# A change to a kernel

A Trainium2 kernel in raw Bass. Each change is traced through the code before it is run; then its result is given, and at the end why.

## The inputs

From the reference program:

~~~python
D_MODEL = 2048
BATCH = 1
SEQ = 256
DEPTH = 1
DEC_BATCH = 8
DEC_SEQ = 4
PAST_LEN = 256
PAGE_SIZE = 128
D_MIX = D_MODEL
CONV_CH = D_MIX // 2
CONV_W = 31
N_HEADS = 8
HEAD_DIM = (D_MIX - CONV_CH) // N_HEADS
ATT_W = N_HEADS * HEAD_DIM
ROT_DIM = HEAD_DIM // 4
ROPE_THETA = 500000.0
WINDOWS = (128, 512, 2048)
DILATIONS = (1, 4, 16)
Q_BLOCK = 128
WIN_MAX = max(WINDOWS)
ATT_SCALE = HEAD_DIM ** -0.5
IN_COLS = 2 * CONV_CH + 3 * ATT_W
N_ADA = 6
PEER_HEADS = 8
PEER_NKEYS = 128
PEER_DK = 128
PEER_TOPK = 16
N_EXPERTS = PEER_NKEYS * PEER_NKEYS
TOK_BLOCK = 128
EPS = 1e-6
kernel_name = 'hymba_conformer_dilated_peer_decode_step'
_drawn_inputs = setup_inputs
def setup_inputs(seed: int = 0) -> dict:
    key = jax.random.key(seed)
    ks = jax.random.split(key, 24)
    def nrm(k, shape, scale):
        return jax.random.normal(k, shape, jnp.float32) * scale
    lw = min(WIN_MAX, PAST_LEN)
    return {
        'x_prompt': nrm(ks[0], (BATCH, SEQ, D_MODEL), 1.0),
        'x_sample': nrm(ks[1], (DEC_BATCH, DEC_SEQ, D_MODEL), 1.0),
        'cache_k': nrm(ks[2], (DEPTH, DEC_BATCH, lw, N_HEADS, HEAD_DIM), 1.0),
        'cache_v': nrm(ks[3], (DEPTH, DEC_BATCH, lw, N_HEADS, HEAD_DIM), 1.0),
        'state_conv': nrm(ks[4], (DEPTH, DEC_BATCH, CONV_W - 1, CONV_CH), 0.5),
        'c_prompt': nrm(ks[5], (BATCH, D_MODEL), 1.0),
        'c_sample': nrm(ks[6], (DEC_BATCH, D_MODEL), 1.0),
        'w_ada': nrm(ks[7], (DEPTH, D_MODEL, N_ADA * D_MODEL), 0.1 * D_MODEL ** -0.5),
        'b_ada': nrm(ks[8], (DEPTH, N_ADA * D_MODEL), 0.01),
        'norm1_g': 1.0 + nrm(ks[9], (DEPTH, D_MODEL), 0.02),
        'w_in': nrm(ks[10], (DEPTH, D_MODEL, IN_COLS), D_MODEL ** -0.5),
        'conv_w': nrm(ks[11], (DEPTH, CONV_W, CONV_CH), CONV_W ** -0.5),
        'conv_b': nrm(ks[12], (DEPTH, CONV_CH), 0.01),
        'conv_ln_g': 1.0 + nrm(ks[13], (DEPTH, CONV_CH), 0.02),
        'conv_ln_b': nrm(ks[14], (DEPTH, CONV_CH), 0.01),
        'attn_out_g': 1.0 + nrm(ks[15], (DEPTH, N_HEADS, HEAD_DIM), 0.02),
        'w_out': nrm(ks[16], (DEPTH, D_MIX, D_MODEL), D_MIX ** -0.5),
        'norm2_g': 1.0 + nrm(ks[17], (DEPTH, D_MODEL), 0.02),
        'peer_wq': nrm(ks[18], (DEPTH, D_MODEL, PEER_HEADS * 2 * PEER_DK), D_MODEL ** -0.5),
        'peer_keys': nrm(ks[19], (DEPTH, PEER_HEADS, 2, PEER_NKEYS, PEER_DK), PEER_DK ** -0.5),
        'peer_u': nrm(ks[20], (DEPTH, N_EXPERTS, D_MODEL), D_MODEL ** -0.5),
        'peer_v': nrm(ks[21], (DEPTH, N_EXPERTS, D_MODEL), PEER_HEADS ** -0.5),
        'final_g': 1.0 + nrm(ks[22], (D_MODEL,), 0.02),
    }
def setup_inputs(seed=0):
    import zlib
    import numpy as np
    out = dict(_drawn_inputs(seed))
    spreads = {}
    factors = {'conv_b': 3.907,
     'conv_ln_g': 25.892,
     'conv_ln_b': 52.957,
     'final_g': 22.194,
     'attn_out_g': 18.397,
     'norm2_g': 14.639}
    for name, (base, spread) in spreads.items():
        noise = np.random.default_rng([zlib.crc32(name.encode()), seed]).standard_normal(out[name].shape)
        drawn = base * np.exp(spread * noise) if base else spread * noise
        out[name] = jnp.asarray(drawn.astype(out[name].dtype))
    for name, factor in factors.items():
        out[name] = (out[name] * factor).astype(out[name].dtype)
    return out
~~~

## The kernel

This version passes the check below. Parts that the changes do not touch are left out, as marked.

~~~python
from contextlib import ExitStack
import concourse.bass as bass
from concourse import mybir
F32 = mybir.dt.float32
F32R = mybir.dt.float32r
U32 = mybir.dt.uint32
ALU = mybir.AluOpType
ACT = mybir.ActivationFunctionType
AX_X = mybir.AxisListType.X
P = 128
D = 2048
KC = D // P
SEQ = 256
DB, DS = 8, 4
TS = DB * DS
T = SEQ + TS
NC = 1 + DB
PAST = 256
CONV_W = 31
HIST = CONV_W - 1
CT = 8
GW_P = HIST + SEQ
GW_S = HIST + DS
GW = GW_P + DB * GW_S
H = 8
E = 128
# ... lines 27 to 29 left out
N_ADA = 6
TOPK = 16
NK = 128
HALF = NK // 2
TB = 32
TBLKS = T // TB
CHUNK = 4
CHUNKS = HALF // CHUNK
NEG = -3.0e38
UNIT = 1024
TOK_TILES = ((0, 128), (128, 128), (256, 32))
ADA_TILES = N_ADA * D // 512
ADA_FIRST = 8
ADA_MIXER = 12
Q_GLU = 2 * ADA_FIRST
Q_QKV = Q_GLU + CT
Q_ADA_MIXER = Q_QKV + 12
Q_OUT = Q_ADA_MIXER + 2 * ADA_MIXER
Q_ADA_LAST = Q_OUT + KC // 2
Q_WQ = Q_ADA_LAST + 2 * (ADA_TILES - ADA_FIRST - ADA_MIXER)
Q_PEER = Q_WQ + KC // 2
# ... lines 51 to 58 stand in the diff
V_CW = 80
V_ADA = V_CW + CT * CONV_W
V_N = V_ADA + N_ADA * KC
# ... lines 62 to 66 left out
def layer_kernel(nc, xT_d, cT_d, glu0_d, w_ada_d, w_in_d, w_out_d, w_q_d, keys_d, u_d, v_d, ck_d, cv_d,
# ... lines 68 to 71 left out
    def at(name, shape, dt, offset):
        return nc.alloc_sbuf_tensor_at(name, shape, dt, offset=offset)
# ... lines 74 to 81 left out
    hi = [sb(f"hi{s}", [P, UNIT], F32R) for s in range(4)]
    lo = [sb(f"lo{s}", [P, UNIT], F32R) for s in range(4)]
    act_hi_at = base[0]
# ... lines 85 to 89 left out
    mods = sb("mods", [P, N_ADA * KC, NC])
# ... lines 91 to 93 left out
    m_a1 = sb("m_a1", [P, KC, NC])
    m_a2 = sb("m_a2", [P, KC, NC])
    m_g2 = sb("m_g2", [P, KC, NC])
    m_g5 = sb("m_g5", [P, KC, NC])
    tmp_s = sb("tmp_s", [P, 2, TS])
    small = sb("small", [P, 64])
    cT = sb("cT", [P, KC, NC])
    c_split = sb("c_split", [P, KC, 2 * NC], F32R)
    ada_row = [sb(f"ada_row{b}", [2 * NC, 512]) for b in range(2)]
    zone = base[0]
    glu = at("glu", [P, CT, GW], F32, zone)
    cache = [at(f"cache{s}", [P, UNIT], F32, zone + 4096 * s) for s in range(4)]
    conv_y = at("conv_y", [P, CT, T], F32, zone + 17920)
    qkvT = at("qkvT", [P, 3 * H, T], F32, zone + 27136)
    v_tok = at("v_tok", [P, 3, H * E], F32, zone + 54784)
# ... lines 109 to 123 stand in the diff
    qpT = at("qpT", [P, KC, T], F32, zone)
    s_tm = at("s_tm", [P, 2 * H, NK], F32, zone + 18432)
    s_work = at("s_work", [P, 2 * H, NK], F32, zone + 45568)
# ... lines 127 to 155 left out
    ident, ones = consts[:, K_ID:K_ID + P], consts[:, K_ONE:K_ONE + P]
    iota = consts[:, K_IOTA:K_IOTA + NK]
    with ExitStack() as ctx:
        def sem(name):
            return ctx.enter_context(nc.semaphore(name))
        zb = ctx.enter_context(nc.psum_tensor("zb", [P, 4, 512], F32))
        vb = ctx.enter_context(nc.psum_tensor("vb", [P, 4, 512], F32))
        raw_in = [sem(f"raw_in{s}") for s in range(4)]
        cache_in = [sem(f"cache_in{s}") for s in range(4)]
        hi_ready = sem("hi_ready")
        lo_ready = sem("lo_ready")
        unit_used = sem("unit_used")
# ... lines 168 to 177 left out
        row_copied = sem("row_copied")
        row_turned = sem("row_turned")
        mods_ready = sem("mods_ready")
# ... lines 181 to 194 left out
        conv_done = sem("conv_done")
        prod_step = sem("prod_step")
        conv_s_done = sem("conv_s_done")
        hist_out = sem("hist_out")
# ... lines 199 to 203 left out
        ln_sqsum = sem("ln_sqsum")
# ... lines 205 to 208 left out
        cache_used = sem("cache_used")
        score_ready = sem("score_ready")
        masked = sem("masked")
        neg_max = sem("neg_max")
        exp_done = sem("exp_done")
# ... lines 214 to 221 stand in the diff
        o_sum = sem("o_sum")
        o_normed = sem("o_normed")
        x1_step = sem("x1_step")
# ... lines 225 to 257 left out
        def load(sp, q, s, dst_src):
            sp.wait_ge(lo_ready, 4 * q + s + 1)
            sp.dma_start(raw[s][:, :] if dst_src[0] is None else dst_src[0], dst_src[1]).then_inc(raw_in[s], 16)
        def split_hi(act, q, s):
            act.wait_ge(raw_in[s], 16 * q + 16)
            act.wait_ge(unit_used, 4 * q + s + 1)
            act.activation(hi[s][:, :], raw[s][:, :], ACT.Copy).then_inc(hi_ready, 1)
        def split_lo(dve, q, s):
            dve.wait_ge(hi_ready, 4 * q + s + 1)
            dve.tensor_tensor(lo[s][:, :], raw[s][:, :], hi[s][:, :].bitcast(F32), ALU.subtract) \
                .then_inc(lo_ready, 1)
        def project(pe, q, parity, tile=None):
            for s in range(4):
# ... lines 271 to 273 left out
                pe.wait_ge(lo_ready, 4 * q + s + 5)
# ... lines 275 to 280 left out
                last.then_inc(unit_used, 1)
# ... lines 282 to 317 left out
        def _(pool):
            pool.wait_ge(vecs_in, 16)
            pool.wait_ge(mods_ready, ADA_FIRST + 2)
            with pool.Fori(0, CT) as ct:
# ... lines 322 to 325 left out
                taps = bass.AP(taps.tensor, taps.offset, [list(taps.ap[0]), [0, DB], [0, DS], [1, CONV_W]])
                out = prod[:, :, :].rearrange("p (b s) w -> p b s w", b=DB)
                pool.tensor_tensor(out, window, taps, ALU.mult).then_inc(prod_step, 1)
                for k, n in enumerate((16, 8, 4, 2)):
# ... lines 330 to 334 left out
                pool.tensor_tensor(conv_y[:, bass.ds(ct, 1), SEQ:T].rearrange("p c t -> p t c"), prod[:, :, 0:1],
                                   prod[:, :, 1:2], ALU.add).then_inc(conv_s_done, 1)
                pool.wait_ge(conv_s_done, ct + 1)
            pool.dma_start(convp_out, glu[:, :, SEQ:GW_P]).then_inc(hist_out, 16)
            for ct in range(CT):
                src = glu[:, ct, GW_P:GW].rearrange("p (b w) -> p b w", b=DB)[:, :, DS:GW_S]
                pool.dma_start(convs_out[:, ct], src).then_inc(hist_out, 16)
            pool.wait_ge(qkv_evac, KV_PAIRS)
# ... lines 343 to 348 stand in the diff
            pool.dma_start(spill_d, xT[:, :, :].rearrange("p k t -> p (k t)")).then_inc(spilled, 16)
            for b in range(2):
                pool.wait_ge(g2_out[b], 16 * ((TBLKS + 1 - b) // 2))
            pool.memset(acc[:, :, :], 0.0).then_inc(acc_zero, 1)
            with pool.Fori(0, CHUNKS) as c:
# ... lines 354 to 366 left out
        def _(act):
            def quad_hi(q):
                for s in range(4):
                    split_hi(act, q, s)
            eps = consts[:, K_EPS:K_EPS + 1]
            def root(total, n, ready, k):
                act.wait_ge(ready, k)
                act.activation(rs[:, :], total, ACT.Sqrt, bias=eps, scale=1.0 / n).then_inc(root_ready, 1)
            for dst, src, arrived in ((cT[:, :, :], cT_d, c_in), (xT[:, :, :], xT_d, x_in),
                                      (consts[:, :], consts_d, consts_in), (vecs[:, :], vecs_d, vecs_in),
                                      (glu[:, :, :], glu0_d, glu0_in), (masks[:, :], masks_d, masks_in)):
                act.dma_start(dst, src).then_inc(arrived, 16)
            act.sem_inc(z_free, 4)
            act.sem_inc(row_copied, 2)
# ... lines 381 to 383 left out
            act.activation(cT[:, :, :], cT[:, :, :], ACT.Silu).then_inc(silu_done, 1)
            act.wait_ge(x_in, 16)
            act.activation(sq[:, :, :], xT[:, :, :], ACT.Square).then_inc(sq_ready, 1)
# ... lines 387 to 400 stand in the diff
            with act.Fori(0, CT // 2) as m:
                for b in range(2):
                    j = 2 * m + b
                    quad_hi(Q_GLU + 1 + j)
                    act.wait_ge(glu_ready, j + 1)
                    act.activation(sig[:, :], zb[:, 2 * b + 1, 0:T], ACT.Sigmoid).then_inc(sig_ready, 1)
            with act.Fori(0, 2) as m:
                for k in range(6):
                    j = 6 * m + k
                    quad_hi(Q_QKV + 1 + j)
                    pair = zb[:, 2 * (k % 2):2 * (k % 2) + 2, 0:T]
                    act.activation(qkvT[:, bass.ds(2 * j, 2), :], pair, ACT.Copy).then_inc(qkv_evac, 1)
            act.wait_ge(rope_done, 5)
            for g in range(6):
                n = TOK_TILES[g // 2][1]
                act.wait_ge(v_turned, g + 1)
                act.activation(v_tok[0:n, g // 2, 512 * (g % 2):512 * (g % 2) + 512], vb[0:n, g % 4, :], ACT.Copy) \
                    .then_inc(v_copied, 1)
# ... lines 419 to 437 stand in the diff
                for lo_c, hi_c, c in JOB_COLS[sample]:
# ... lines 439 to 464 stand in the diff
                                   vb[:, 3, 256:384].rearrange("p (h t) -> p h t", h=4), ACT.Copy) \
# ... lines 466 to 471 stand in the diff
            act.activation(sq_head[:, 0:4, :], zb[:, :, 0:T], ACT.Sqrt, bias=eps, scale=1.0 / E)
            act.activation(sq_head[:, 4:8, :], vb[:, :, 0:T], ACT.Sqrt, bias=eps, scale=1.0 / E) \
                .then_inc(root_ready, 1)
            act.wait_ge(ln_z, 1)
            for ct in range(CT):
# ... lines 477 to 481 left out
            act.activation(act_hi[:, 0:CT, :], conv_y[:, :, :], ACT.Copy).then_inc(h_hi, 1)
            act.wait_ge(o_normed, 1)
            act.activation(act_hi[:, CT:KC, :], oT, ACT.Copy).then_inc(h_hi, 1)
            with act.Fori(0, KC // 2) as j:
                quad_hi(Q_OUT + 1 + j)
# ... lines 487 to 495 stand in the diff
            with act.Fori(0, KC // 4) as m:
                for b in range(2):
                    quad_hi(Q_WQ + 1 + 2 * m + b)
                    act.activation(qpT[:, bass.ds(4 * m + 2 * b, 2), :], zb[:, 2 * b:2 * b + 2, 0:T], ACT.Copy) \
                        .then_inc(qp_copied, 1)
            def score_copy(tt):
# ... lines 502 to 505 left out
                act.activation(s_tm[0:n, :, :].rearrange("p (b k) d -> p b (k d)", b=4), vb[0:n, :, :], ACT.Copy) \
# ... lines 507 to 512 left out
            for tt, (t0, n) in enumerate(TOK_TILES):
# ... lines 514 to 520 left out
            def gate_block(blk, b, first):
                if not first:
                    act.wait_ge(g2_out[b], 8 * blk - 8 * b)
                for k in range(4):
# ... lines 525 to 527 left out
                    for half, out in enumerate((G[:, :, bass.ds(blk, 1), :, 8 * k:8 * k + 8]
                                                .rearrange("p c b e t -> p t (c b) e"),
                                                stage[b][:, :, :, 8 * k:8 * k + 8].rearrange("p c e t -> p t c e"))):
                        src = rows[:, :, HALF * half:HALF * (half + 1)].rearrange("p t (c e) -> p t c e", e=CHUNK)
# ... lines 532 to 543 left out
            def gelu(pair, b):
                act.wait_ge(w_ready, pair + 1)
                act.activation(gl[b][:, :, :], zb[:, 2 * b:2 * b + 2, 0:T], ACT.Gelu).then_inc(gelu_done, 1)
# ... lines 547 to 552 left out
            with act.Fori(0, (PAIRS - 2) // 2) as m:
# ... lines 554 to 558 left out
            root(zb[:, 0, 0:T], D, stat_ready, 3)
        @block.tensor
        def _(pe):
            pe.sem_inc(unit_used, 4)
            pe.sem_inc(row_turned, 2)
            pe.sem_inc(g_ready, 2)
            def channel_sum(out, src, chunks, done):
                for k in range(chunks):
                    last = pe.matmul(out, ones, src[:, k, :], start=(k == 0), stop=(k == chunks - 1))
                last.then_inc(done, 1)
            pe.wait_ge(consts_in, 16)
            pe.wait_ge(sq_ready, 1)
# ... lines 571 to 598 stand in the diff
                    project(pe, Q_GLU + 2 * m + b, b, 2 * (2 * m + b))
            with pe.Fori(0, 6) as m:
                for b in range(2):
                    project(pe, Q_QKV + 2 * m + b, b, 2 * CT + 2 * (2 * m + b))
            pe.wait_ge(masks_in, 16)
            with pe.Fori(0, 4) as i:
                pe.wait_ge(qkv_evac, 2 * i + 2)
                pe.wait_ge(rope_done, i + 1)
                for t in range(4):
                    last = pe.matmul(vb[:, t, 0:T], masks[0:ROT, M_PERM:M_PERM + P],
                                     qkvT[0:ROT, 4 * i + t, :], start=True, stop=True)
# ... lines 610 to 612 left out
            for g in range(6):
# ... lines 614 to 616 left out
                for h in range(4):
                    last = pe.transpose(vb[0:n, g % 4, P * h:P * h + P],
                                        qkvT[:, 2 * H + 4 * (g % 2) + h, t0:t0 + n], ident)
                last.then_inc(v_turned, 1)
# ... lines 621 to 658 stand in the diff
                if n:
                    pe.wait_ge(pT_ready, n)
                pe.transpose(vb[:, 2, 0:128], ex[n % 2][:, 0:128], ident)
                pe.transpose(vb[:, 2, 128:256], ex[n % 2][:, 128:256], ident)
                if sample:
                    last = pe.transpose(vb[0:TS, 2, 256:384], ex[n % 2][:, 256:288], ident)
# ... lines 665 to 709 stand in the diff
                bank = (zb if h < 4 else vb)[:, h % 4, 0:T]
                last = pe.matmul(bank, ones, sq_at[:, h, :], start=True, stop=True)
            last.then_inc(o_sum, 1)
            pe.wait_ge(h_split, 2)
            with pe.Fori(0, KC // 4) as m:
                for b in range(2):
# ... lines 716 to 724 stand in the diff
                for b in range(2):
                    project(pe, Q_WQ + 2 * m + b, b, 2 * (CT + 12 + KC // 2) + 2 * (2 * m + b))
            def key_scores(tt):
# ... lines 728 to 730 left out
                for hp in range(2 * H):
                    last = pe.matmul(vb[0:n, hp // 4, P * (hp % 4):P * (hp % 4) + P], qpT[:, hp, t0:t0 + n],
# ... lines 733 to 737 left out
            for tt, (t0, n) in enumerate(TOK_TILES):
# ... lines 739 to 754 left out
            def mix_experts(i, b, q):
                pe.wait_ge(w_ready, i + 3)
                for s in range(4):
                    pe.wait_ge(lo_ready, 4 * q + s + 5)
# ... lines 759 to 769 left out
                    last.then_inc(unit_used, 1)
# ... lines 771 to 785 left out
        def _(dve):
# ... lines 787 to 792 left out
            def quad_lo(q):
                for s in range(4):
                    split_lo(dve, q, s)
# ... lines 796 to 802 left out
            def modulate(op, by):
                mark(dve.tensor_tensor(hF[:, :, 0:SEQ], hF[:, :, 0:SEQ], by[:, :, 0:1].to_broadcast([P, KC, SEQ]), op))
                view = hF[:, :, SEQ:T].rearrange("p k (b s) -> p k b s", b=DB)
                return dve.tensor_tensor(view, view, by[:, :, 1:NC].unsqueeze(3).to_broadcast([P, KC, DB, DS]), op)
            def part_lo(k0, k1, src):
                return dve.tensor_tensor(act_lo[:, k0:k1, :], src, act_hi[:, k0:k1, :].bitcast(F32), ALU.subtract)
            dve.sem_inc(lo_ready, 4)
            dve.sem_inc(mods_ready, 2)
# ... lines 811 to 816 left out
            dve.tensor_copy(c_split[:, :, 0:NC], cT[:, :, :]).then_inc(c_ready, 1)
            dve.wait_ge(c_ready, 1)
            dve.tensor_tensor(c_split[:, :, NC:2 * NC], cT[:, :, :], c_split[:, :, 0:NC].bitcast(F32), ALU.subtract) \
                .then_inc(c_ready, 1)
            dve.wait_ge(x_in, 16)
            inverse_rms(1)
# ... lines 823 to 839 stand in the diff
            def scale_rows(out, i, g):
                mark(dve.scalar_tensor_tensor(out[:, :, :], mod(i), 1.0,
                                              vecs[:, g:g + KC].unsqueeze(2).to_broadcast([P, KC, NC]),
# ... lines 843 to 853 left out
            with dve.Fori(0, CT // 2) as m:
                for b in range(2):
                    j = 2 * m + b
                    quad_lo(Q_GLU + 1 + j)
                    dve.wait_ge(sig_ready, j + 1)
                    row = glu[:, bass.ds(j, 1), :]
                    dve.tensor_tensor(row[:, :, HIST:GW_P], zb[:, 2 * b:2 * b + 1, 0:SEQ],
                                      sig[:, 0:SEQ].unsqueeze(1), ALU.mult).then_inc(z_half, 1)
# ... lines 862 to 867 left out
            dve.wait_ge(z_half, CT)
# ... lines 869 to 886 left out
            dve.wait_ge(conv_s_done, CT)
            dve.tensor_tensor(conv_y[:, :, SEQ:T], conv_y[:, :, SEQ:T],
                              vecs[:, V_CB:V_CB + CT].unsqueeze(2).to_broadcast([P, CT, TS]), ALU.add) \
                .then_inc(conv_done, 1)
            dve.wait_ge(masks_in, 16)
            cos, sin = (over(masks[0:ROT, c:c + T], 4) for c in (M_RC, M_RS))
            with dve.Fori(0, 4) as i:
                rows = qkvT[0:ROT, bass.ds(4 * i, 4), :]
                dve.wait_ge(rope_perm, i + 1)
                dve.tensor_tensor(r_t[:, :, :], vb[0:ROT, :, 0:T], sin, ALU.mult).then_inc(rope_step, 1)
# ... lines 897 to 904 left out
            def front(n):
                sample = JOBS[n][1]
# ... lines 907 to 909 left out
                dve.wait_ge(score_ready, n + 1)
                dve.scalar_tensor_tensor(sc[n % 2][:, 0:width], vb[:, n % 2, 0:width], SCALE,
                                         masks[:, neg:neg + width], ALU.mult, ALU.add).then_inc(masked, 1)
                dve.wait_ge(masked, n + 1)
# ... lines 914 to 917 left out
            def back(n):
                sample = JOBS[n][1]
                cnt = M_CS if sample else M_CP
                dve.wait_ge(exp_done, n + 1)
                for c0, c1, c in JOB_COLS[sample]:
                    col = small[:, 6 * n + c + 2:6 * n + c + 3]
                    mark(dve.tensor_tensor_reduce(ex[n % 2][:, c0:c1], ex[n % 2][:, c0:c1],
                                                  masks[:, cnt + c0:cnt + c1], 1.0, 0.0, ALU.mult, ALU.add, col))
                settle()
                for c0, c1, c in JOB_COLS[sample]:
                    mark(dve.reciprocal(small[:, 6 * n + c + 4:6 * n + c + 5], small[:, 6 * n + c + 2:6 * n + c + 3]))
                settle()
                for c0, c1, c in JOB_COLS[sample]:
                    last = dve.tensor_scalar(ex[n % 2][:, c0:c1], ex[n % 2][:, c0:c1],
                                             small[:, 6 * n + c + 4:6 * n + c + 5], None, ALU.mult)
                last.then_inc(prob_ready, 1)
# ... lines 934 to 945 stand in the diff
            dve.wait_ge(root_ready, 3)
            mark(dve.reciprocal(sq_head[:, :, :], sq_head[:, :, :]))
# ... lines 948 to 953 left out
            part_lo(0, CT, conv_y[:, :, :])
            dve.wait_ge(h_hi, 3)
            dve.wait_ge(o_normed, 1)
            part_lo(CT, KC, oT).then_inc(h_split, 1)
            with dve.Fori(0, KC // 4) as m:
                for b in range(2):
                    j = 2 * m + b
                    quad_lo(Q_OUT + 1 + j)
                    dve.wait_ge(unit_used, 4 * (Q_OUT + j) + 8)
                    for t in range(2):
                        gate = m_g2[:, bass.ds(2 * j + t, 1), 0]
                        x = xT[:, bass.ds(2 * j + t, 1), 0:SEQ]
                        dve.scalar_tensor_tensor(x, zb[:, 2 * b + t:2 * b + t + 1, 0:SEQ], gate, x, ALU.mult, ALU.add)
                    dve.wait_ge(x1_tile, j + 1)
                    for t in range(2):
                        gate = m_g2[:, bass.ds(2 * j + t, 1), 1:NC].rearrange("p k b -> p (k b)")
                        last = dve.tensor_tensor(tmp_s[:, t, :].rearrange("p (b s) -> p b s", b=DB),
                                                 zb[:, 2 * b + t, SEQ:T].rearrange("p (b s) -> p b s", b=DB),
                                                 gate.unsqueeze(2).to_broadcast([P, DB, DS]), ALU.mult)
# ... lines 973 to 975 left out
                    x = xT[:, bass.ds(2 * j, 2), SEQ:T]
# ... lines 977 to 979 left out
            inverse_rms(4)
            times_rms()
# ... lines 982 to 990 stand in the diff
            dve.wait_ge(mods_ready, ADA_TILES + 2)
            gate_rows(m_g5, 5)
            with dve.Fori(0, KC // 2) as j:
                quad_lo(Q_WQ + 1 + j)
                dve.wait_ge(qp_copied, j + 1)
                dve.sem_inc(z_free, 2)
            for tt, (t0, n) in enumerate(TOK_TILES):
# ... lines 998 to 1085 left out
            def add_sums(pair, q, s, q_next):
                for d in range(2):
                    if d == 0:
                        dve.wait_ge(vb_ready, 4 * pair + s + 1)
                    else:
                        if s and q_next is not None:
                            split_lo(dve, q_next, s - 1)
                        dve.wait_ge(unit_used, 4 * q + s + 5)
                    out = acc[:, 4 * s + 2 * d:4 * s + 2 * d + 2, :]
                    dve.tensor_tensor(out, out, vb[:, 2 * d:2 * d + 2, 0:T], ALU.add).then_inc(vb_free, 2)
# ... lines 1096 to 1132 left out
def kernel(**a):
# ... lines 1134 to 1152 left out
    for at, v in ((V_G1, a["norm1_g"]), (V_G2, a["norm2_g"]), (V_GF, a["final_g"]), (V_LNG, a["conv_ln_g"]),
                  (V_LNB, a["conv_ln_b"]), (V_CB, a["conv_b"]), (V_AG, a["attn_out_g"]), (V_ADA, a["b_ada"])):
# ... lines 1155 to 1161 left out
    consts[:2 * NC, K_SEL:K_SEL + NC] = np.tile(np.eye(NC), (2, 1))
# ... lines 1163 to 1172 left out
    sample = np.concatenate([patterns(PAST + s - np.arange(PAST)[None]),
# ... lines 1174 to 1206 left out
~~~

## The check

Each version is built for the chip and then run in the instruction-level simulator with its race detector on. The run must end, and the outputs must be finite and agree with the reference within bounds. A version can fail by a data race, a semaphore race, a deadlock, NaN or inf, wrong values, a read of memory that it has not written, or a refusal by the build. The simulator fills memory that was never written with NaN and refuses most reads of bytes that still belong to an earlier tile.

## Change 1, to the kernel above

~~~diff
--- before.py
+++ after.py
@@ -51,8 +51,11 @@
 PAIRS = NK // 2
 KV_PAIRS = 3 * H // 2
 G_GROUPS = T // 8
+ZB = TS + DS
 JOBS = [(0, 0), (1, 0), (2, 0), (3, 0), (0, 1), (4, 0), (5, 0), (6, 0), (7, 0), (1, 1)]
 ADA_BESIDE = (1, 1, 1, 2, 1, 1, 1, 1, 2, 1)
+def ada_steps(n):
+    return range(2 * sum(ADA_BESIDE[:n]), 2 * sum(ADA_BESIDE[:n + 1]))
 JOB_COLS = (((0, 128, 0), (128, 384, 1)), ((0, 288, 0),))
 V_G1, V_G2, V_GF = 0, 16, 32
 V_LNG, V_LNB, V_CB, V_AG = 48, 56, 64, 72
@@ -109,15 +112,17 @@
     sc = [at(f"sc{b}", [P, 384], F32, zone + 67072 + 1536 * b) for b in range(2)]
     ex = [at(f"ex{b}", [P, 384], F32, zone + 70144 + 1536 * b) for b in range(2)]
     pT = at("pT", [P, 384], F32, zone + 73216)
-    sT = at("sT", [P, 384], F32, zone + 74752)
+    o_row = at("o_row", [P, P], F32, zone + 74752)
     prod = at("prod", [P, TS, CONV_W], F32, zone + 67072)
     sig = at("sig", [P, T], F32, zone + 71040)
     masks = at("masks", [P, M_N], F32, zone + 76288)
+    zq = at("zq", [P, 4, DB * ZB], F32, zone + 84480)
     keysT = at("keysT", [P, 2 * H, NK], F32, zone + 78592)
     r_t = at("r_t", [ROT, 4, T], F32, zone + 54784)
     sq_head = at("sq_head", [P, H, T], F32, zone + 27136)
     sq = at("sq", [P, KC, T], F32, act_hi_at)
     sq_ln = at("sq_ln", [P, CT, T], F32, act_hi_at)
+    zp = at("zp", [P, 2 * 4, DB * ZB], F32, act_hi_at + 9216)
     sq_at = at("sq_at", [P, H, T], F32, act_hi_at + 18432 + 9216)
     hF = at("hF", [P, KC, T], F32, zone + 27136)
     oT = qkvT[:, 2 * H:3 * H, :]
@@ -214,8 +219,10 @@
         prob_ready = sem("prob_ready")
         prob_turned = sem("prob_turned")
         pT_ready = sem("pT_ready")
-        sT_ready = sem("sT_ready")
-        sT_copied = sem("sT_copied")
+        zero_ready = sem("zero_ready")
+        zq_ready = sem("zq_ready")
+        o_rows = sem("o_rows")
+        o_rows_copied = sem("o_rows_copied")
         o_ready = sem("o_ready")
         o_copied = sem("o_copied")
         o_sq = sem("o_sq")
@@ -343,6 +350,24 @@
             pool.dma_start(v_out, qkvT[:, 2 * H:3 * H, :]).then_inc(v_out_done, 16)
             pool.wait_ge(rope_done, 5)
             pool.dma_start(k_out, qkvT[:, H:2 * H, :]).then_inc(k_out_done, 16)
+            pool.wait_ge(unit_used, 4 * Q_ADA_MIXER + 4)
+            pool.memset(zq[:, :, :], 0.0).then_inc(zero_ready, 1)
+            pool.memset(zp[:, :, :], 0.0).then_inc(zero_ready, 1)
+            pool.wait_ge(conv_done, 1)
+            pool.wait_ge(hist_out, 16 * (1 + CT))
+            pool.wait_ge(zero_ready, 2)
+            for n in range(32):
+                if n in (4, 12):
+                    g = n // 8
+                    if g:
+                        pool.wait_ge(score_ready, 5)
+                    pool.tensor_copy(zq[:, :, :].rearrange("p h (b x) -> p h b x", x=ZB)[:, :, :, 0:DS],
+                                     qkvT[:, 4 * g:4 * g + 4, SEQ:T].rearrange("p h (b s) -> p h b s", b=DB)) \
+                        .then_inc(zq_ready, 1)
+                if n >= 4:
+                    pool.wait_ge(cache_used, n - 3)
+                src = (ck_d, cv_d)[n // 8 % 2][4 * (n // 16) + n % 8 // 2, n % 2]
+                pool.dma_start(cache[n % 4][:, :], src).then_inc(cache_in[n % 4], 16)
             pool.wait_ge(prob_ready, len(JOBS))
             pool.dma_start(keysT[:, :, :], keys_d).then_inc(keys_in, 16)
             pool.wait_ge(h_split, 3)
@@ -387,14 +412,16 @@
             act.wait_ge(consts_in, 16)
             root(vb[:, 2, 0:T], D, stat_ready, 1)
             quad_hi(0)
-            def ada_tile(q, n, b):
-                quad_hi(q + 1)
-                quad_hi(q + 2)
+            def ada_out(n, b):
                 act.wait_ge(row_turned, n + 1)
                 act.activation(ada_row[b][:, :], zb[0:2 * NC, b, :], ACT.Copy).then_inc(row_copied, 1)
-            with act.Fori(0, ADA_FIRST // 2) as m:
-                for b in range(2):
-                    ada_tile(2 * (2 * m + b), 2 * m + b, b)
+            def ada_tiles(q0, n0, count):
+                with act.Fori(0, count // 2) as m:
+                    for b in range(2):
+                        quad_hi(q0 + 4 * m + 2 * b + 1)
+                        quad_hi(q0 + 4 * m + 2 * b + 2)
+                        ada_out(n0 + 2 * m + b, b)
+            ada_tiles(0, 0, ADA_FIRST)
             act.wait_ge(h_ready, 1)
             act.activation(act_hi[:, :, :], hF[:, :, :], ACT.Copy).then_inc(h_hi, 1)
             act.wait_ge(mods_ready, ADA_FIRST + 2)
@@ -419,19 +446,8 @@
             act.wait_ge(ln_centred, 1)
             act.activation(sq_ln[:, :, :], conv_y[:, :, :], ACT.Square).then_inc(ln_sq, 1)
             act.wait_ge(v_out_done, 16)
-            def load_cache(first, last):
-                for n in range(first, min(last, 32)):
-                    if n >= 4:
-                        act.wait_ge(cache_used, n - 3)
-                    src = (ck_d, cv_d)[n // 8 % 2][4 * (n // 16) + n % 8 // 2, n % 2]
-                    act.dma_start(cache[n % 4][:, :], src).then_inc(cache_in[n % 4], 16)
             def exps(n):
-                g, sample = JOBS[n]
-                if sample:
-                    load_cache(16 * g + 4, 16 * g + 12)
-                    act.wait_ge(sT_ready, g + 1)
-                    act.activation(sT[:, 0:256], zb[:, 2, 0:256], ACT.Copy)
-                    act.activation(sT[0:TS, 256:384], zb[0:TS, 2, 256:384], ACT.Copy).then_inc(sT_copied, 1)
+                sample = JOBS[n][1]
                 act.wait_ge(neg_max, n + 1)
                 if n >= 2:
                     act.wait_ge(prob_turned, n - 1)
@@ -439,26 +455,23 @@
                     last = act.activation(ex[n % 2][:, lo_c:hi_c], sc[n % 2][:, lo_c:hi_c], ACT.Exp,
                                           bias=small[:, 6 * n + c:6 * n + c + 1])
                 last.then_inc(exp_done, 1)
-            act.wait_ge(conv_done, 1)
-            act.wait_ge(hist_out, 16 * (1 + CT))
-            load_cache(0, 4)
-            exps(0)
-            root(zb[:, 1, 0:T], CT * P, ln_sqsum, 1)
-            for n, (g, sample) in enumerate(JOBS):
-                if n + 1 < len(JOBS):
-                    exps(n + 1)
-                for t in range(sum(ADA_BESIDE[:n]), sum(ADA_BESIDE[:n + 1])):
-                    ada_tile(Q_ADA_MIXER + 2 * t, ADA_FIRST + t, t % 2)
+            def probs_out(n):
+                sample = JOBS[n][1]
                 act.wait_ge(prob_turned, n + 1)
                 if n:
                     act.wait_ge(o_ready, n)
                 if sample:
-                    act.activation(pT[:, 0:256], vb[:, 2, 0:256], ACT.Copy)
+                    act.wait_ge(zero_ready, 2)
+                    act.activation(zp[:, :, :].rearrange("p h (b x) -> p h b x", x=ZB)[:, :, :, 0:DS],
+                                   vb[:, 2, 0:256].rearrange("p (h b s) -> p h b s", h=8, b=DB), ACT.Copy)
                     act.activation(pT[0:TS, 256:384], vb[0:TS, 2, 256:384], ACT.Copy).then_inc(pT_ready, 1)
                 else:
                     act.activation(pT[:, :], vb[:, 2, 0:384], ACT.Copy).then_inc(pT_ready, 1)
+            def attention_out(n):
+                g, sample = JOBS[n]
                 if sample:
-                    load_cache(16 * g + 12, 16 * g + 20)
+                    act.wait_ge(o_rows, g + 1)
+                    act.activation(o_row[:, :], vb[:, 3, 256:384], ACT.Copy).then_inc(o_rows_copied, 1)
                 act.wait_ge(o_ready, n + 1)
                 if sample:
                     act.activation(oT[:, 4 * g:4 * g + 4, SEQ:T],
@@ -466,6 +479,24 @@
                         .then_inc(o_copied, 1)
                 else:
                     act.activation(oT[:, g, 0:SEQ], vb[:, 3, 0:256], ACT.Copy).then_inc(o_copied, 1)
+            def ada_step(k):
+                quad_hi(Q_ADA_MIXER + k + 1)
+                if k % 2:
+                    ada_out(ADA_FIRST + k // 2, k // 2 % 2)
+            exps(0)
+            root(zb[:, 1, 0:T], CT * P, ln_sqsum, 1)
+            for n in range(len(JOBS)):
+                ada = ada_steps(n)
+                ada_step(ada[0])
+                probs_out(n)
+                ada_step(ada[1])
+                if n + 1 < len(JOBS):
+                    exps(n + 1)
+                for k in ada[2:3]:
+                    ada_step(k)
+                attention_out(n)
+                for k in ada[3:4]:
+                    ada_step(k)
             act.wait_ge(o_copied, len(JOBS))
             act.activation(sq_at[:, :, :], oT, ACT.Square).then_inc(o_sq, 1)
             act.wait_ge(o_sum, 1)
@@ -487,9 +518,7 @@
             act.wait_ge(x1_tile, KC // 2 + 1)
             act.activation(sq[:, :, :], xT[:, :, :], ACT.Square).then_inc(sq_ready, 1)
             root(vb[:, 0, 0:T], D, stat_ready, 2)
-            with act.Fori(0, (ADA_TILES - ADA_FIRST - ADA_MIXER) // 2) as m:
-                for b in range(2):
-                    ada_tile(Q_ADA_LAST + 2 * (2 * m + b), ADA_FIRST + ADA_MIXER + 2 * m + b, b)
+            ada_tiles(Q_ADA_LAST, ADA_FIRST + ADA_MIXER, ADA_TILES - ADA_FIRST - ADA_MIXER)
             act.wait_ge(h_ready, 2)
             act.activation(act_hi[:, :, :], hF[:, :, :], ACT.Copy).then_inc(h_hi, 1)
             act.wait_ge(h_split, 3)
@@ -571,28 +600,40 @@
             channel_sum(vb[:, 2, 0:T], sq, KC, stat_ready)
             pe.wait_ge(c_ready, 2)
             sel = consts[0:2 * NC, K_SEL:K_SEL + NC]
-            def ada_tile(q, n, b):
-                pe.wait_ge(row_copied, n + 1)
-                for k in range(8):
-                    s = k % 4
-                    pe.wait_ge(lo_ready, 4 * q + k + 5)
+            def ada_quad(q, n, b, part):
+                if part == 0:
+                    pe.wait_ge(row_copied, n + 1)
+                for s in range(4):
+                    k = 4 * part + s
+                    pe.wait_ge(lo_ready, 4 * q + s + 5)
                     for j in range(2):
-                        first, final = k == 0 and j == 0, k == 7 and j == 1
                         c = c_split[:, 2 * k + j, :]
-                        pe.matmul(zb[0:2 * NC, b, :], c, hi[s][:, 512 * j:512 * j + 512], start=first, stop=False)
+                        pe.matmul(zb[0:2 * NC, b, :], c, hi[s][:, 512 * j:512 * j + 512],
+                                  start=(k == 0 and j == 0), stop=False)
                         last = pe.matmul(zb[0:2 * NC, b, :], c, lo[s][:, 512 * j:512 * j + 512],
-                                         start=False, stop=final)
+                                         start=False, stop=(k == 7 and j == 1))
                     last.then_inc(unit_used, 1)
+            def turn_row(n, b):
                 pe.wait_ge(row_copied, n + 3)
-                pe.wait_ge(mods_ready, n + 1)
+                pe.wait_ge(mods_ready, n + 2)
                 for c in range(4):
                     at_c = 64 * b + NC * c
                     last = pe.matmul(zb[:, 3, at_c:at_c + NC], ada_row[b][:, c * P:(c + 1) * P], sel,
                                      start=True, stop=True)
                 last.then_inc(row_turned, 1)
-            with pe.Fori(0, ADA_FIRST // 2) as m:
-                for b in range(2):
-                    ada_tile(2 * (2 * m + b), 2 * m + b, b)
+            def ada_tiles(q0, n0, count):
+                def tile(n, b, first):
+                    ada_quad(q0 + 2 * n, n0 + n, b, 0)
+                    if not first:
+                        turn_row(n0 + n - 1, 1 - b)
+                    ada_quad(q0 + 2 * n + 1, n0 + n, b, 1)
+                tile(0, 0, True)
+                with pe.Fori(0, count // 2 - 1) as m:
+                    tile(2 * m + 1, 1, False)
+                    tile(2 * m + 2, 0, False)
+                tile(count - 1, 1, False)
+                turn_row(n0 + count - 1, 1)
+            ada_tiles(0, 0, ADA_FIRST)
             pe.wait_ge(h_split, 1)
             with pe.Fori(0, CT // 2) as m:
                 for b in range(2):
@@ -621,38 +662,33 @@
             pe.wait_ge(conv_done, 1)
             channel_sum(zb[:, 0, 0:T], conv_y, CT, ln_sum)
             pe.wait_ge(v_copied, 6)
-            def scores(n):
+            def scores(n, part):
                 g, sample = JOBS[n]
+                if part == 0 and n >= 2:
+                    pe.wait_ge(masked, n - 1)
                 if not sample:
-                    if n >= 2:
-                        pe.wait_ge(masked, n - 1)
-                    q, k = qkvT[:, g, :], qkvT[:, H + g, :]
-                    pe.matmul(vb[:, n % 2, 0:128], q[:, 0:128], k[:, 0:128], start=True, stop=True)
-                    pe.matmul(vb[:, n % 2, 128:384], q[:, 128:256], k[:, 0:256], start=True, stop=True) \
-                        .then_inc(score_ready, 1)
+                    if part == 0:
+                        q, k = qkvT[:, g, :], qkvT[:, H + g, :]
+                        pe.matmul(vb[:, n % 2, 0:128], q[:, 0:128], k[:, 0:128], start=True, stop=True)
+                        pe.matmul(vb[:, n % 2, 128:384], q[:, 128:256], k[:, 0:256], start=True, stop=True) \
+                            .then_inc(score_ready, 1)
                     return
-                if g:
-                    pe.wait_ge(sT_copied, g)
-                for hb in range(8):
+                pe.wait_ge(zq_ready, g + 1)
+                for hb in range(4 * part, 4 * part + 4):
                     u = 16 * g + hb
                     pe.wait_ge(cache_in[u % 4], 16 * (u // 4) + 16)
-                    h, b0 = hb // 2, 4 * (hb % 2)
-                    for b in range(4):
-                        for c in range(2):
-                            col = 128 * c + TS * h + DS * (b0 + b)
-                            last = pe.matmul(zb[:, 2, col:col + DS], cache[u % 4][:, 256 * b + P * c:256 * b + P * c + P],
-                                             qkvT[:, 4 * g + h, SEQ + DS * (b0 + b):SEQ + DS * (b0 + b) + DS],
-                                             start=True, stop=True)
+                    h = hb // 2
+                    for j in range(4):
+                        b = 4 * (hb % 2) + j
+                        last = pe.matmul(vb[TS * h:TS * h + TS, n % 2, 0:PAST], zq[:, h, TS * b:TS * b + TS],
+                                         cache[u % 4][:, PAST * j:PAST * j + PAST],
+                                         start=(b == 0), stop=(b == DB - 1))
                     last.then_inc(cache_used, 1)
-                for h in range(4):
-                    last = pe.matmul(zb[0:TS, 2, 256 + TS * h:256 + TS * h + TS], qkvT[:, H + 4 * g + h, SEQ:T],
-                                     qkvT[:, 4 * g + h, SEQ:T], start=True, stop=True)
-                last.then_inc(sT_ready, 1)
-                pe.wait_ge(sT_copied, g + 1)
-                pe.wait_ge(masked, n - 1)
-                pe.transpose(vb[:, n % 2, 0:128], sT[:, 0:128], ident)
-                pe.transpose(vb[:, n % 2, 128:256], sT[:, 128:256], ident)
-                pe.transpose(vb[:, n % 2, 256:288], sT[0:TS, 256:384], ident[0:TS, 0:TS]).then_inc(score_ready, 1)
+                for h in range(2 * part, 2 * part + 2):
+                    last = pe.matmul(vb[TS * h:TS * h + TS, n % 2, PAST:PAST + TS], qkvT[:, 4 * g + h, SEQ:T],
+                                     qkvT[:, H + 4 * g + h, SEQ:T], start=True, stop=True)
+                if part:
+                    last.then_inc(score_ready, 1)
             def turn(n):
                 sample = JOBS[n][1]
                 pe.wait_ge(prob_ready, n + 1)
@@ -665,45 +701,62 @@
                 else:
                     last = pe.transpose(vb[:, 2, 256:384], ex[n % 2][:, 256:384], ident)
                 last.then_inc(prob_turned, 1)
-            def mix_values(n):
+            def mix_values(n, part):
                 g, sample = JOBS[n]
-                pe.wait_ge(pT_ready, n + 1)
-                if n:
-                    pe.wait_ge(o_copied, n)
+                if part == 0:
+                    pe.wait_ge(pT_ready, n + 1)
+                    if n:
+                        pe.wait_ge(o_copied, n)
                 if not sample:
-                    v = v_tok[:, :, P * g:P * g + P]
-                    pe.matmul(vb[:, 3, 0:256], v[:, 0, :], pT[:, 0:256], start=True, stop=False)
-                    pe.matmul(vb[:, 3, 128:256], v[:, 1, :], pT[:, 256:384], start=False, stop=True) \
-                        .then_inc(o_ready, 1)
+                    if part == 0:
+                        v = v_tok[:, :, P * g:P * g + P]
+                        pe.matmul(vb[:, 3, 0:256], v[:, 0, :], pT[:, 0:256], start=True, stop=False)
+                        pe.matmul(vb[:, 3, 128:256], v[:, 1, :], pT[:, 256:384], start=False, stop=True) \
+                            .then_inc(o_ready, 1)
                     return
-                for h in range(4):
-                    out = 256 + TS * h
+                for h in range(2 * part, 2 * part + 2):
+                    out = vb[TS * h:TS * h + TS, 3, 256:384]
                     for bh in range(2):
                         u = 16 * g + 8 + 2 * h + bh
                         pe.wait_ge(cache_in[u % 4], 16 * (u // 4) + 16)
-                        for b in range(4):
-                            at_b = DS * (4 * bh + b)
+                        for j in range(4):
+                            b = 4 * bh + j
                             for c in range(2):
-                                col = 128 * c + TS * h + at_b
-                                last = pe.matmul(vb[:, 3, out + at_b:out + at_b + DS],
-                                                 cache[u % 4][:, 512 * c + P * b:512 * c + P * b + P],
-                                                 pT[:, col:col + DS], start=(bh == 0 and b == 0 and c == 0),
-                                                 stop=False)
+                                last = pe.matmul(out, zp[:, 4 * c + h, TS * b:TS * b + TS],
+                                                 cache[u % 4][:, 512 * c + P * j:512 * c + P * j + P],
+                                                 start=(b == 0 and c == 0), stop=False)
                         last.then_inc(cache_used, 1)
-                    last = pe.matmul(vb[:, 3, out:out + TS], v_tok[0:TS, 2, P * (4 * g + h):P * (4 * g + h) + P],
-                                     pT[0:TS, 256 + TS * h:256 + TS * h + TS], start=False, stop=True)
-                last.then_inc(o_ready, 1)
-            scores(0)
+                    last = pe.matmul(out, pT[0:TS, 256 + TS * h:256 + TS * h + TS],
+                                     v_tok[0:TS, 2, P * (4 * g + h):P * (4 * g + h) + P], start=False, stop=True)
+                if part:
+                    last.then_inc(o_rows, 1)
+                    pe.wait_ge(o_rows_copied, g + 1)
+                    pe.transpose(vb[:, 3, 256:384], o_row[:, :], ident).then_inc(o_ready, 1)
+            def ada_step(k):
+                t = k // 2
+                ada_quad(Q_ADA_MIXER + k, ADA_FIRST + t, t % 2, k % 2)
+                if k and k % 2 == 0:
+                    turn_row(ADA_FIRST + t - 1, (t - 1) % 2)
+            scores(0, 0)
             pe.wait_ge(ln_sq, 1)
             channel_sum(zb[:, 1, 0:T], sq_ln, CT, ln_sqsum)
             pe.wait_ge(root_ready, 2)
             for n in range(len(JOBS)):
-                if n + 1 < len(JOBS):
-                    scores(n + 1)
-                for t in range(sum(ADA_BESIDE[:n]), sum(ADA_BESIDE[:n + 1])):
-                    ada_tile(Q_ADA_MIXER + 2 * t, ADA_FIRST + t, t % 2)
+                ada, more = ada_steps(n), n + 1 < len(JOBS)
+                if more:
+                    scores(n + 1, 0)
+                ada_step(ada[0])
+                if more:
+                    scores(n + 1, 1)
                 turn(n)
-                mix_values(n)
+                ada_step(ada[1])
+                mix_values(n, 0)
+                for k in ada[2:3]:
+                    ada_step(k)
+                mix_values(n, 1)
+                for k in ada[3:4]:
+                    ada_step(k)
+            turn_row(ADA_FIRST + ADA_MIXER - 1, 1)
             pe.wait_ge(o_sq, 1)
             pe.wait_ge(mods_ready, ADA_FIRST + ADA_MIXER + 2)
             for h in range(H):
@@ -716,9 +769,7 @@
                     project(pe, Q_OUT + 2 * m + b, b, 2 * (CT + 12) + 2 * (2 * m + b))
             pe.wait_ge(sq_ready, 2)
             channel_sum(vb[:, 0, 0:T], sq, KC, stat_ready)
-            with pe.Fori(0, (ADA_TILES - ADA_FIRST - ADA_MIXER) // 2) as m:
-                for b in range(2):
-                    ada_tile(Q_ADA_LAST + 2 * (2 * m + b), ADA_FIRST + ADA_MIXER + 2 * m + b, b)
+            ada_tiles(Q_ADA_LAST, ADA_FIRST + ADA_MIXER, ADA_TILES - ADA_FIRST - ADA_MIXER)
             pe.wait_ge(h_split, 3)
             pe.wait_ge(mods_ready, ADA_TILES + 2)
             with pe.Fori(0, KC // 4) as m:
@@ -823,17 +874,25 @@
             times_rms()
             quad_lo(0)
             dve.wait_ge(vecs_in, 16)
-            def ada_tile(q, n, b):
-                quad_lo(q + 1)
-                quad_lo(q + 2)
+            def take_mods(n, b):
                 dve.wait_ge(row_turned, n + 3)
                 dve.tensor_tensor(mods[:, bass.ds(4 * n, 4), :],
                                   zb[:, 3, 64 * b:64 * b + 4 * NC].rearrange("p (c r) -> p c r", c=4),
                                   vecs[:, bass.ds(V_ADA + 4 * n, 4)].unsqueeze(2).to_broadcast([P, 4, NC]),
                                   ALU.add).then_inc(mods_ready, 1)
-            with dve.Fori(0, ADA_FIRST // 2) as m:
-                for b in range(2):
-                    ada_tile(2 * (2 * m + b), 2 * m + b, b)
+            def ada_tiles(q0, n0, count):
+                def tile(n, b, first):
+                    quad_lo(q0 + 2 * n + 1)
+                    if not first:
+                        take_mods(n0 + n - 1, 1 - b)
+                    quad_lo(q0 + 2 * n + 2)
+                tile(0, 0, True)
+                with dve.Fori(0, count // 2 - 1) as m:
+                    tile(2 * m + 1, 1, False)
+                    tile(2 * m + 2, 0, False)
+                tile(count - 1, 1, False)
+                take_mods(n0 + count - 1, 1)
+            ada_tiles(0, 0, ADA_FIRST)
             dve.wait_ge(mods_ready, ADA_FIRST + 2)
             def mod(i):
                 return mods[:, KC * i:KC * i + KC, :]
@@ -934,12 +993,20 @@
             front(0)
             inverse_rms(2)
             dve.tensor_tensor(conv_y[:, :, :], conv_y[:, :, :], over(rs[:, :], CT), ALU.mult).then_inc(ln_z, 1)
+            def ada_step(k):
+                quad_lo(Q_ADA_MIXER + k + 1)
+                if k and k % 2 == 0:
+                    take_mods(ADA_FIRST + k // 2 - 1, (k // 2 - 1) % 2)
             for n in range(len(JOBS)):
+                ada = ada_steps(n)
+                ada_step(ada[0])
+                back(n)
+                ada_step(ada[1])
                 if n + 1 < len(JOBS):
                     front(n + 1)
-                back(n)
-                for t in range(sum(ADA_BESIDE[:n]), sum(ADA_BESIDE[:n + 1])):
-                    ada_tile(Q_ADA_MIXER + 2 * t, ADA_FIRST + t, t % 2)
+                for k in ada[2:4]:
+                    ada_step(k)
+            take_mods(ADA_FIRST + ADA_MIXER - 1, 1)
             dve.wait_ge(mods_ready, ADA_FIRST + ADA_MIXER + 2)
             scale_rows(m_a2, 4, V_G2)
             gate_rows(m_g2, 2)
@@ -982,9 +1049,7 @@
             mark(modulate(ALU.mult, m_a2))
             settle()
             modulate(ALU.add, mod(3)).then_inc(h_ready, 1)
-            with dve.Fori(0, (ADA_TILES - ADA_FIRST - ADA_MIXER) // 2) as m:
-                for b in range(2):
-                    ada_tile(Q_ADA_LAST + 2 * (2 * m + b), ADA_FIRST + ADA_MIXER + 2 * m + b, b)
+            ada_tiles(Q_ADA_LAST, ADA_FIRST + ADA_MIXER, ADA_TILES - ADA_FIRST - ADA_MIXER)
             dve.wait_ge(h_hi, 4)
             dve.wait_ge(h_ready, 2)
             part_lo(0, KC, hF[:, :, :]).then_inc(h_split, 1)
~~~

### Trace

**Step 1. The hunks.**
- Constants: `ZB = 36`; `ada_steps(n)`.
- SBUF: `sT` becomes `o_row`; new `zq` at zone+84480 and `zp` at act_hi_at+9216.
- Semaphores: `sT_ready` and `sT_copied` go; `zero_ready`, `zq_ready`, `o_rows`, `o_rows_copied` come.
- Pool: memsets, `zq` copies, cache DMAs.
- Act: `ada_out`, `ada_tiles`; `load_cache` removed; `probs_out`, `attention_out`; new job loop.
- PE: `ada_quad`, `turn_row` (waits `mods_ready` n+2); scores and mixes go to column tiles of `vb` banks n%2 and 3; new job loop.
- DVE: `take_mods`, `ada_tiles`, new job loop.

**Step 2. Space.** `zq` and `zp` rows have 288 floats. `zq` covers zone+84480..89088, which is past the start of `keysT` (78592) plus its 8192 bytes, and it overlaps `keysT` on 84480..86784. The sizes of `masks` and of SBUF are left out. `zp` takes 9216 bytes at act_hi_at+9216..18432. That is after `sq_ln` (0..9216) and inside `act_hi`/`sq`.

**Step 3. `zp` memset.** Are `act_hi` readers finished? The wait is `unit_used` ≥ 4·Q_ADA_MIXER+4 = 148. That is the seed of 4 plus four units for each of quads 0..35, so the last QKV projection is complete.

Later, `act_hi[:, CT:KC]` is written after `o_normed`, which follows `o_ready` 10. That write is ordered after the last `zp` read.

**Step 4. `keysT` over `zq`.** The DMA waits on `prob_ready` 10. That follows `exp_done` 10, `masked` 10 and `score_ready` 10, the last `zq` read, so it is ordered.

**Step 5. `zq` copies.**
- n=4 has g=0 and n=12 has g=1.
- The g=0 copy follows `rope_done` 5 and `zero_ready` 2.
- Job 4's scores give `score_ready` 5, and that guards the g=1 rewrite.
- PE waits on `zq_ready` g+1.
- Window b is columns 32b..32b+31. Block b's data sits at 36b, which is position 4b. Block b−1 ends at 36b−33, outside the window, and block b+1 starts at 36b+36, also outside. For b=7 the window 224..255 holds 252..255.
- `cnt` weights and row order (h, b, s) match the old transposed layout.

**Step 6. Cache ring.** Pool issues loads 0–3, the copy, then load n after `cache_used` ≥ n−3. PE consumes u = 0..7 (scores of job 4), 8..15 (mix), 16..23 and 24..31.

At n=12 pool waits on `score_ready` 5, which needs only u ≤ 7. Pool passes `prob_ready` 10 after load 31. Load 31 needs u=27 used in `mix_values(9,0)`, and that needs nothing further from pool. No cycle forms here.

**Step 7. Seeds.** `row_copied` 2, `row_turned` 2, `mods_ready` 2, `lo_ready` 4, `unit_used` 4.
- `ada_out(n)` waits only on `row_turned` ≥ n+1, meaning turn n−2 has read `ada_row[b]`.
- Completion of tile n's matmuls comes from `quad_hi(q0+2n+2)`, whose last wait is `unit_used` ≥ 4(q0+2n+2)+4. That means all of quad q0+2n+1 is used.
- In the job loop, odd k runs `quad_hi(Q+k+1)`, which needs quad Q+k done. That is part 1 of tile k//2, so the same order holds.

**Step 8. Prologue run.**
- PE: quad 0, quad 1, quad 2 (waits `row_copied` 2), then `turn_row(0)` (waits `row_copied` 3, `mods_ready` 2).
- Act: hi 1, hi 2, `ada_out(0)`. Hi 2 needs quad 1 used.
- DVE: lo 1, lo 2, lo 3, then `take_mods(0)`. Lo 3 needs hi 3, which needs quad 2 used, and quad 2 precedes the turn.
- `turn_row(1)` waits on `mods_ready` 3, which is `take_mods(0)`. That take precedes lo 4 and needs only turn 0.
- For count=8 the tiles are 0, then 1..6 in the loop, then 7. For count=4 the loop makes one trip.

**Step 9. Bank `zb[:,3]`.** Turn n waits for take n−1 (`mods_ready` n+2), and take n waits for turn n (`row_turned` n+3). The two alternate strictly on that bank.

For banks 0 and 1: tile n part 0 waits on `row_copied` n+1, the copy of tile n−2 from the same bank. Act's copy of tile n−1 reads the other bank.

The first mixer tile (n=8) writes bank 0, which holds `ln_sum`. `root_ready` 2 follows `ln_sq`, which follows `ln_centred`. The reader of `ln_sum` is in lines left out. Bank 1 is read by root 2 and is covered by the same wait.

**Step 10. Job loop, job 0 (ada 0, 1).**
- PE: scores(1), quad 36, turn(0) [`prob_ready` 1], quad 37 [lo 37], mix(0).
- Act: exps(0), hi 37, probs_out(0), hi 38, `ada_out(8)`, exps(1), attention_out(0).
- DVE: lo 37, back(0), lo 38, front(1).

Each wait is met in turn. Hi 38 needs quad 37, which follows turn(0). Exps(1) needs front(1), which follows lo 38 and so hi 38, issued earlier. Mix(0) needs `pT_ready` 1, already given.

**Step 11. Job 3 (ada 6..9) and job 4.**
- PE: scores(4,0), quad 6, turn_row(10), scores(4,1), turn(3), quad 7, mix, quad 8, turn_row(11), quad 9.
- `turn_row(11)` needs `ada_out(11)` at Act's k=7, and take 10 at DVE's k=6. Both come earlier.
- DVE front(4) needs `score_ready` 5, given before turn(3).
- In job 4, `mix_values(4,1)` waits on `o_rows_copied` 1. Act's order is hi(k=11), exps(5), `o_row` copy. Exps(5) needs front(5), after scores(5,0), which PE has already issued.

No cycle appears.

**Step 12. Score bank.** `masked` ≥ n−1 at part 0 frees bank n%2.

Per head h, b=0 has `start=True` on quadrant h only. Head 2·part's group is complete before its new-key matmul with `start=True` clears the bits. The Trainium skill's page "PSUM — Partial Sum Buffer" says that such a start clears bits and leaves data. Part 0 covers hb 0..3, which is heads 0 and 1, matching the heads of the new-key matmuls. Output start partitions are 0, 32, 64 and 96, the legal column tile positions.

**Step 13. Mix in bank 3.** `o_copied` ≥ n precedes the writes. The last matmul has K=32 rows at partition 0, the row tile position the old code also used, while the others are full K. All start at row 0 and complete in program order.

- The `o_row` copy waits on `o_rows`. The transpose waits on `o_rows_copied`. The `oT` copy waits on `o_ready`.
- The `o_row` rewrite in job 9 against job 4's transpose read: Act has waited on `o_ready` 5.
- The transposed layout is [e, (h, t)], which matches `h=4`.

**Step 14. `zp` fill.** `vb[:,2,0:256]` has columns 128c+32h+4b+s, so the index is 4c+h, as read. The rewrite in job 9 follows `o_ready` ≥ 9. The `zp` copy has no increment of its own. PE relies on `pT_ready` from the next activation on the same FIFO engine, the same pairing as the removed pT copy.

**Step 15. Reordering of `ex` and `sc`.** Exps(n+1) waits on `prob_turned` n. Front(n+1) writes `sc` last read by exps(n−1); back(n) has waited on `exp_done` n+1. Turn(n) waits on `pT_ready` n for bank 2.

**Step 16. Cache over `glu`.** `conv_done` 1 and `hist_out` 144 move to pool unchanged. The old issuer had also passed `ln_centred`. `conv_done` is incremented by the DVE add that follows the prompt convolution. If the left-out lines also increment it, the value 1 would be weaker; those lines are not printed.

`zq` against `masks`: `M_N` is left out. The offset 84480 leaves 2048 columns for it.

**Step 17. Weighing.** No printed line yields a certain fault. The riskiest new access is the `zq` rewrite together with the `keysT` DMA over it, closed by `pool.wait_ge(score_ready, 5)` and `prob_ready` 10. Residual risk lies in the unseen size of `masks` and in the cache loads over `glu`. The forecast is a pass.

Verdict before the run: it passes the check (chance of passing: 66 in 100).

### Result

The version passed the check.

## Why change 1 passed

A near version failed with a data race:

~~~text
PsumBankConflict: PSUM bank conflict (core 0): PE WRITE(zb) and the earlier DVE READ(zb) both use PSUM bank 3, partitions 0-31, and nothing orders them: the earlier instruction is DVE instruction #75 and engine PE is only synchronized with DVE instructions through #74.
Prior Instruction I-6200 : DVE TensorTensor wait:S[row_turned]>=9 out=[dt.float32@mods_64_set+216:[[864, 128], [1, 36]]] in=[dt.float32@zb_set+1536:[[2048, 128], [1, 36]], dt.float32@vecs_65_set+352:[[424, 128], [1, 4], [0, 9]]] op=AluOpType.add  update:S[mods_ready]++1
[cut]
~~~

From that version to this one:

~~~diff
--- before.py
+++ after.py
@@ -616,5 +616,5 @@
             def turn_row(n, b):
                 pe.wait_ge(row_copied, n + 3)
-                pe.wait_ge(mods_ready, n + 1)
+                pe.wait_ge(mods_ready, n + 2)
                 for c in range(4):
                     at_c = 64 * b + NC * c
~~~

The deferred `turn_row` writes `zb[:, 3, at_c:at_c + NC]` while DVE's `take_mods` reads the same bank: even tiles use columns 0..35, odd tiles 64..99. The Trainium skill's page "PSUM — Partial Sum Buffer" states that two engines on one bank and quadrant collide even at disjoint columns, so PE and DVE must alternate.

`mods_ready` is seeded with 2 and each take adds 1, so take n−1 brings it to n+2. `pe.wait_ge(mods_ready, n + 2)` holds turn n behind take n−1, and `dve.wait_ge(row_turned, n + 3)` holds take n behind turn n.

The near version waits for n+1, which is take n−2 only. Its message names a DVE read waiting on `row_turned>=9`: take 6, at `zb_set+1536` (bank 3, column 0). The message is cut before naming the write; by the code it is turn 7, PE's next write to bank 3 after turn 6, whose wait of 8 covers take 5 where 9 is needed.

The same `n + 1` stood in the earlier kernel. There PE's `lo_ready` waits for tile n's second quad needed a `split_lo` that DVE issued after take n−1. Inside `ada_tiles` that chain survives for every turn but the last: in the first group turn n follows quad 2n+2, whose `quad_lo` DVE issues after take n−1. The closing `turn_row(n0 + count - 1, 1)`, turn 7, follows quad 15, and DVE issues take 6 after the `quad_lo` of quad 15, so there the chain is gone. The simulator pass settles nothing about the chip (not run).

The trace in hindsight. The forecast was right. Step 9 decided it: turn n waits for take n−1, take n for turn n. The last step ranked `zq` riskiest rather than bank 3. Step 2 is garbled: it says `zq` lies "past the start of `keysT` (78592) plus its 8192 bytes", but that sum is 86784 and `zq` starts at 84480, below it; the overlap 84480..86784 given next is right. Steps 9 and 16 rested on left-out lines (the reader of `ln_sum`, `M_N`, further increments of `conv_done`), and step 13 on the unprinted rule of the checker for the K=32 matmul. The pass settles these for the simulator.

To carry over. When a PE write into a PSUM bank is moved relative to its neighbours in a software pipeline, recount its wait, seeds included, against the most recent read of that bank by another engine, even at disjoint columns. An older, weaker wait may have been safe only through a chain of other waits that the move breaks.
